# A change to a kernel

A Trainium2 kernel in raw Bass. Each change is traced through the code before it is run; then its result is given, and at the end why.

## The inputs

From the reference program:

~~~python
D_MODEL = 1024
BATCH = 1
SEQ = 512
DEPTH = 2
MEM_LEN = 256
GRID_W = 64
CHUNK = 128
Q_BLOCK = 128
EPS = 1e-6
GM_GROUPS = 4
GM_GROUP_DIM = 128
GM_WIDTH = GM_GROUPS * GM_GROUP_DIM
HEAD_DIM = 64
N_Q_HEADS = 8
N_KV_HEADS = 2
Q_PER_KV = N_Q_HEADS // N_KV_HEADS
ATT_WIDTH = N_Q_HEADS * HEAD_DIM
KV_WIDTH = N_KV_HEADS * HEAD_DIM
ROPE_THETA = 10000.0
MIX_WIDTH = GM_WIDTH + ATT_WIDTH
IN_WIDTH = 2 * GM_WIDTH + ATT_WIDTH + 2 * KV_WIDTH
SPLITS = (GM_WIDTH, 2 * GM_WIDTH, 2 * GM_WIDTH + ATT_WIDTH, 2 * GM_WIDTH + ATT_WIDTH + KV_WIDTH)
X_HEADS = 4
X_HEAD_DIM = D_MODEL // X_HEADS
N_EXPERTS = 16
EC_FACTOR = 2
EXPERT_FF = 1024
PLE_DIM = 256
N_EVEN = (DEPTH + 1) // 2
N_ODD = DEPTH // 2
RWKV_HEADS = 8
RWKV_HEAD_DIM = 64
RWKV_WIDTH = RWKV_HEADS * RWKV_HEAD_DIM
DECAY_RANK = 64
ICLR_RANK = 64
GATE_RANK = 128
RWKV_SHIFT_COLS = 3 * RWKV_WIDTH + DECAY_RANK + ICLR_RANK
RWKV_COLS = RWKV_SHIFT_COLS + GATE_RANK
RWKV_GN_EPS = 64e-5
HYENA_COLS = 3 * HYENA_WIDTH
def setup_inputs(seed=0):
    out = dict(first_inputs(seed))
    for name, value in second_inputs(seed + 1).items():
        if name != "x":
            out[name + "_2"] = value
    return out
def setup_inputs(seed=0):
    import zlib
    import numpy as np
    out = dict(_drawn_inputs(seed))
    spreads = {}
    factors = {'xattn_norm_g': 4.101,
     'mem_norm_g': 3.825,
     'rwkv_w_up_2': 2.758,
     'rwkv_a0_2': 6.008,
     'rwkv_ln_w_2': 8.0,
     'rwkv_ln_b_2': 8.0,
     'hy_f_freq_2': 2.73,
     'na_norm_2': 8.0,
     'na_q_g_2': 8.0,
     'na_k_g_2': 8.0,
     'na_rpb_2': 8.0,
     'ffn_norm_2': 4.071,
     'ffn_conv_b_2': 4.104,
     'ple_norm_2': 150.154}
    for name, (base, spread) in spreads.items():
        noise = np.random.default_rng([zlib.crc32(name.encode()), seed]).standard_normal(out[name].shape)
        drawn = base * np.exp(spread * noise) if base else spread * noise
        out[name] = jnp.asarray(drawn.astype(out[name].dtype))
    for name, factor in factors.items():
        out[name] = (out[name] * factor).astype(out[name].dtype)
    return out
~~~

## The kernel

This version passes the check below. Parts that the changes do not touch are left out, as marked.

~~~python
import math
from contextlib import ExitStack, contextmanager
import numpy as np
import concourse.bass as bass
from concourse import mybir
F32 = mybir.dt.float32
F32R = mybir.dt.float32r
U32 = mybir.dt.uint32
ALU = mybir.AluOpType
ACT = mybir.ActivationFunctionType
AX_X = mybir.AxisListType.X
P = 128
T = 512
D = 1024
KT = D // P
TT = T // P
BANK = 512
EPS = 1e-6
GRID_W = 64
MEM = 256
HEAD = 64
HALF = 64
N_EXPERTS = 16
CAP = 2 * T // N_EXPERTS
# ... lines 25 to 47 left out
    def lend(self, tiles, until, at=0):
# ... lines 49 to 71 left out
        src, cols = self.pieces[i]
# ... lines 73 to 77 left out
    def sbuf(self, ctx, name, shape, dtype=F32):
        self.made += 1
        return ctx.enter_context(self.nc.sbuf_tensor(f"{name}_{self.made}", shape, dtype))
# ... lines 81 to 88 left out
def linker(eng, sem):
    count = [0]
    def link(ins):
        count[0] += 1
        ins.then_inc(sem, 1)
        eng.wait_ge(sem, count[0])
        return ins
    return link
def piece_shapes(rows, cols, tall=KT * P, wide=SLOT_COLS):
    return [(r, min(tall, rows - r), c, min(wide, cols - c)) for c in range(0, cols, wide) for r in range(0, rows, tall)]
def col_pieces(flat, rows, cols, tall=KT * P, wide=SLOT_COLS):
    out, at = [], 0
# ... lines 101 to 110 left out
class Job:
    def __init__(self, src, rows, outs_of, evac, engine, n_tok=T, gain=None, norm=None, made_by=None, wait_made=None,
# ... lines 113 to 115 left out
        self.src, self.rows, self.outs_of, self.evac, self.engine = src, rows, outs_of, evac, engine
        self.n_tok, self.gain, self.norm, self.made_by, self.wait_made = n_tok, gain, norm, made_by, wait_made
        self.lag, self.after, self.tall, self.made_at = lag, after or {}, tall, made_at
        self.outs = [o for outs in outs_of for o in outs]
        self.bank, self.ordinal, self.whole, self.unit = ({} for _ in range(4))
class Norm:
    def __init__(self, src, tiles, inv_n, n_tok=T, by_token=False, gain=None, square_at=0, spread_at=0, root_at=None,
                 made_by=None, wait_made=None, keep=None, weight=None, eps=0):
        self.keep, self.weight, self.eps = keep, weight, eps
        self.src, self.tiles, self.inv_n, self.n_tok, self.by_token = src, list(tiles), inv_n, n_tok, by_token
# ... lines 126 to 130 left out
        self.job, self.tile0, self.ks, self.piece, self.c0, self.cols, self.outs = job, tile0, ks, piece, c0, cols, outs
# ... lines 132 to 134 left out
class Chain:
# ... lines 136 to 139 left out
    def __init__(self, K, ctx, jobs, norms, sems, slots=9, banks=8):
        self.K, self.ring, self.jobs, self.norms, self.slots, self.banks = K, K.ring, jobs, norms, slots, banks
        (self.src_hi, self.src_lo, self.src_used, self.w_hi, self.w_lo, self.ready, em_act, em_dve, self.squared,
         self.added, self.spread, self.rooted, self.inverse, self.rescaled, self.alink, self.dlink, self.plink) = sems
# ... lines 144 to 150 left out
        if any(n.keep is None for n in norms):
# ... lines 152 to 156 left out
    def lay_out(self):
# ... lines 158 to 178 left out
        for n, norm in enumerate(self.norms):
# ... lines 180 to 183 left out
            at = (norm.user.begins if norm.user else 0) + norm.spread_at
            self.units[at].spreads.append(norm)
        assert [n for x in self.units for n in x.spreads] == [n for n in self.norms if n.keep is None]
        block, holder = 0, [-1] * self.BLOCKS
# ... lines 188 to 229 left out
        inv = res = 0
# ... lines 231 to 248 left out
    def kept(self, eng, job, i):
# ... lines 250 to 324 left out
    def scalar(self, act):
        link = linker(act, self.alink)
        def weights(u):
# ... lines 328 to 332 left out
            act.copy(self.whi[:, 0:len(unit.ks), unit.slot * P:unit.slot * P + unit.cols],
                     self.ring.view(unit.piece)[:, :, unit.c0:unit.c0 + unit.cols]).then_inc(self.w_hi, 1)
        def source(t):
# ... lines 336 to 339 left out
            to, src = there(self.xhi[:, t % self.slots, 0:job.n_tok]), here(job.src(k)[:, 0:job.n_tok])
            if job.gain is None:
                act.copy(to, src).then_inc(self.src_hi, 1)
            else:
                act.activation(to, src, ACT.Copy, scale=job.gain[:, k:k + 1]).then_inc(self.src_hi, 1)
# ... lines 345 to 351 left out
        def root(norm):
            act.wait_ge(self.spread, norm.n + 1)
            if norm.n >= self.ROOTS:
# ... lines 355 to 360 left out
                act.wait_ge(self.inverse, old.inverted)
            act.activation(self.roots(norm)[0], self.K.psum[:, norm.bank % self.banks, 0:norm.n_tok], ACT.Sqrt,
                           bias=self.K.eps[:, norm.eps:norm.eps + 1], scale=norm.inv_n).then_inc(self.rooted, 1)
            if norm.user and any(norm.user.engine(i) == "act" for i in range(len(norm.user.outs))):
                act.wait_ge(self.inverse, norm.inverted)
        self.walk(weights, source, square, root, lambda unit: self.evacuate("act", act, link, unit),
                  lambda unit: self.follow("act", act, link, unit))
    def vector(self, dve):
        link = linker(dve, self.dlink)
# ... lines 370 to 390 left out
        def root(norm):
            row, col = self.roots(norm)
            dve.wait_ge(self.rooted, norm.n + 1)
            dve.reciprocal(row, row).then_inc(self.inverse, 1)
            if norm.by_token:
                dve.wait_ge(self.inverse, norm.inverted - 1)
# ... lines 397 to 406 left out
                ins.then_inc(self.inverse, 1)
            dve.wait_ge(self.inverse, norm.inverted)
# ... lines 409 to 416 left out
    def gpsimd(self, pool):
        link = linker(pool, self.plink)
        q = 0
        for norm in self.norms:
            total = norm.keep if norm.keep is not None else self.sums[:, norm.n % 2, 0:norm.n_tok]
            square = lambda q: self.square[:, q % 2, 0:norm.n_tok]
            if norm.n >= 2:
                pool.wait_ge(self.spread, norm.n - 1)
# ... lines 425 to 432 left out
    def tensor(self, pe):
# ... lines 434 to 470 left out
        def after(unit):
# ... lines 472 to 475 left out
            for norm in unit.spreads:
                pe.wait_ge(self.added, norm.added)
                bank_free(norm.bank)
                pe.matmul(self.K.psum[:, norm.bank % self.banks, 0:norm.n_tok], self.K.ones, self.sums[:, norm.n % 2, 0:norm.n_tok],
                          start=True, stop=True).then_inc(self.spread, 1)
# ... lines 481 to 500 left out
        block, sems = ctx.enter_context(stage(nc, *Chain.SEMS, *names))
# ... lines 502 to 530 left out
        ins = pe.matmul(to[:, 2 * t:2 * t + 2], src[:, t * P:(t + 1) * P], K.ones_head[:, 0:P:HALF], start=True, stop=True)
    return ins
def head_norms(K, parts, fold=False):
# ... lines 534 to 537 left out
    with ExitStack() as ctx:
        sq = K.sbuf(ctx, "squares", [P, 4, T])
        root = K.sbuf(ctx, "roots", [P, n, TT, 2])
        block, (sq_ready, sq_act, summed, root_ready, inverse, spread, scaled) = ctx.enter_context(stage(
            nc, "squares_dve", "squares_act", "squares_summed", "roots_ready", "inverse_roots_ready", "roots_spread", "scaled"))
# ... lines 543 to 559 left out
        def _(pe):
            for i, (_, _, m) in enumerate(items):
                pe.wait_ge(sq_act if i % 2 else sq_ready, i // 2 + 1)
                at = (i - first[m]) * TT * 2
                sum_heads(pe, K, K.psum[:, m, at:at + 2 * TT], sq[:, i % 4, :]).then_inc(summed, 1)
            for i, (_, _, m) in enumerate(items):
                pe.wait_ge(inverse, m + 1)
                if i >= 6:
                    pe.wait_ge(scaled, i - 5)
                spread_heads(pe, K, K.psum[:, 2 + i % 6, :], root[:, i]).then_inc(spread, 1)
        @block.vector
        def _(dve):
# ... lines 572 to 575 left out
            for m in range(len(parts)):
                dve.wait_ge(root_ready, m + 1)
                dve.reciprocal(root[:, of_part(m)], root[:, of_part(m)]).then_inc(inverse, 1)
            for i, (src, gain, _) in enumerate(items):
                dve.wait_ge(spread, i + 1)
                dve.scalar_tensor_tensor(out=src, in0=src, scalar=gain, in1=K.psum[:, 2 + i % 6, :],
                                         op0=ALU.mult, op1=ALU.mult).then_inc(scaled, 1)
def attention(K, heads, n_keys, q_of, k_of, v_of, out_of, scale, window=False):
# ... lines 584 to 588 left out
    with ExitStack() as ctx:
        prob = K.sbuf(ctx, "probs", [P, 3, n_keys])
        probT = K.sbuf(ctx, "probs_t", [P, 2, n_s, T])
        scored = K.sbuf(ctx, "biased_scores", [P, 3, n_keys]) if window else None
        st = K.sbuf(ctx, "softmax_stats", [P, 3, 4])
# ... lines 594 to 603 left out
        def _(sp):
            K.ring.feed(sp, 0)
            if window:
# ... lines 607 to 609 left out
                for h in range(nh):
                    if h >= 2:
                        sp.wait_ge(exp_done, TT * (h - 1))
# ... lines 613 to 617 left out
        def _(pe):
            def score(i):
                h, qt = divmod(i, TT)
                if i >= 3:
                    pe.wait_ge(exp_done, i - 2)
                for k in range(n_k):
                    ins = pe.matmul(ps_s(i), q_of(h, k, qt), k_of(h, k), start=k == 0, stop=k == n_k - 1)
                ins.then_inc(scores, 1)
            def turn(i):
                pe.wait_ge(prob_ready, i + 1)
                if i >= 2:
                    pe.wait_ge(turned_kept, i - 1)
                for s in range(n_s):
                    ins = pe.transpose(ps_t(i)[:, s * P:(s + 1) * P], prob[:, i % 3, s * P:(s + 1) * P], K.ident)
                ins.then_inc(turned, 1)
            def out(h):
                pe.wait_ge(turned_kept, TT * (h + 1))
                for d in range(n_d):
                    p0, o = base(h), n_d * h + d
                    if o >= 3:
                        pe.wait_ge(out_kept, o - 2)
# ... lines 639 to 641 left out
                    ins.then_inc(out_ready, 1)
# ... lines 643 to 651 left out
        def keep(dve, h):
            for d in range(n_d):
                dve.wait_ge(out_ready, n_d * h + d + 1)
# ... lines 655 to 658 left out
                dve.tensor_copy(out_of(h, d), src).then_inc(out_kept, 1)
        @block.vector
        def _(dve):
            link = linker(dve, dlink)
            def row_max(i):
                b = i % 3
                dve.wait_ge(scores, i + 1)
                src = ps_s(i)
                if window:
                    h, qt = divmod(i, TT)
# ... lines 669 to 674 left out
                dve.tensor_scalar(st[:, b, 1:2], st[:, b, 0:1], -scale, None, ALU.mult).then_inc(nmax_ready, 1)
            row_max(0)
            for i in range(n):
# ... lines 678 to 680 left out
                dve.wait_ge(exp_done, i + 1)
                link(dve.reciprocal(st[:, b, 3:4], st[:, b, 2:3]))
                dve.tensor_scalar(prob[:, b, :], prob[:, b, :], st[:, b, 3:4], None, ALU.mult)\
                    .then_inc(prob_ready, 1)
# ... lines 685 to 688 left out
        def _(act):
            def copy(i):
                act.wait_ge(turned, i + 1)
                h, qt = divmod(i, TT)
                if h >= 2 and qt == 0:
                    act.wait_ge(out_ready, n_d * (h - 1))
                act.copy(probT[:, h % 2, :, qt * P:(qt + 1) * P], ps_t(i).rearrange("p (s q) -> p s q", q=P))\
                    .then_inc(turned_kept, 1)
            def exponential(i):
                b = i % 3
                act.wait_ge(nmax_ready, i + 1)
                if i >= 3:
                    act.wait_ge(turned, i - 2)
                src = scored[:, b, :] if window else ps_s(i)
                act.activation(prob[:, b, :], src, ACT.Exp, bias=st[:, b, 1:2], scale=scale,
                               accum_out=st[:, b, 2:3]).then_inc(exp_done, 1)
# ... lines 705 to 720 left out
def paired_attention(K, pairs, q_of, k_of, v_of, out_of, roots):
    nc = K.nc
    n = pairs * TT
    with ExitStack() as ctx:
        prob = K.sbuf(ctx, "probs", [P, 3, 2, T])
        probT = K.sbuf(ctx, "probs_t", [P, 2, 2, TT, T])
        st = K.sbuf(ctx, "softmax_stats", [P, 3, 8])
        (block, (scores, dlink, nmax_ready, exp_done, prob_ready, turned, turned_kept, out_ready, out_kept)) = \
            ctx.enter_context(stage(nc, "scores_ready", "dve_link", "neg_max_ready", "exp_done", "probs_ready",
                                    "probs_turned", "turned_kept", "output_ready", "output_kept"))
        MAX, NMAX, SUM, INV = (slice(2 * i, 2 * i + 2) for i in range(4))
# ... lines 732 to 736 left out
        def _(pe):
            def score(j):
                p, qt = divmod(j, TT)
                if j >= 2:
                    pe.wait_ge(exp_done, 2 * (j - 1))
                for a in range(2):
                    ins = pe.matmul(K.psum[:, 2 * (j % 2) + a, :], q_of(p, a, qt), k_of(p, a), start=True, stop=True)
                ins.then_inc(scores, 1)
            def turn(j):
                if j:
                    pe.wait_ge(turned_kept, j)
                for a in range(2):
                    pe.wait_ge(prob_ready, 2 * j + a + 1)
                    for s in range(TT):
                        ins = pe.transpose(K.psum[:, 4 + a, s * P:(s + 1) * P], prob[:, j % 3, a, s * P:(s + 1) * P], K.ident)
                ins.then_inc(turned, 1)
            def out(j):
                p, qt = divmod(j, TT)
                mine = slice(qt * P, (qt + 1) * P)
                pe.wait_ge(turned_kept, j + 1)
                if p >= 2 and qt == 0:
                    pe.wait_ge(out_kept, p - 1)
# ... lines 759 to 762 left out
                if qt == TT - 1:
                    ins.then_inc(out_ready, 1)
# ... lines 765 to 774 left out
        def _(dve):
            link = linker(dve, dlink)
            def row_max(j):
                b = j % 3
                dve.wait_ge(scores, j + 1)
                link(dve.reduce_max(st[:, b, MAX], score_banks(j), AX_X))
                p, qt = divmod(j, TT)
                dve.tensor_tensor(st[:, b, NMAX], st[:, b, MAX], roots[:, 1, p, qt, :], ALU.mult).then_inc(nmax_ready, 1)
            def keep(p):
                dve.wait_ge(out_ready, p + 1)
                src = K.psum[:, 6 + p % 2, :]
                dve.tensor_copy(out_of(p), src).then_inc(out_kept, 1)
            row_max(0)
            row_max(1)
            for j in range(n):
                b = j % 3
                dve.wait_ge(exp_done, 2 * (j + 1))
                link(dve.reciprocal(st[:, b, INV], st[:, b, SUM]))
                for a in range(2):
                    dve.tensor_scalar(prob[:, b, a, :], prob[:, b, a, :], st[:, b, 6 + a:7 + a], None, ALU.mult)\
                        .then_inc(prob_ready, 1)
# ... lines 796 to 801 left out
        def _(act):
            def exponential(j):
                b = j % 3
                act.wait_ge(nmax_ready, j + 1)
                if j >= 3:
                    act.wait_ge(turned, j - 2)
                for a in range(2):
                    src = K.psum[:, 2 * (j % 2) + a, :]
                    act.activation(prob[:, b, a, :], src, ACT.Exp, bias=st[:, b, 2 + a:3 + a],
                                   scale=roots[:, 0, j // TT, j % TT, a:a + 1],
                                   accum_out=st[:, b, 4 + a:5 + a]).then_inc(exp_done, 1)
            def copy(j):
                p, qt = divmod(j, TT)
                act.wait_ge(turned, j + 1)
                if p >= 2 and qt == 0:
                    act.wait_ge(out_ready, p - 1)
                for a in range(2):
                    ins = act.copy(probT[:, p % 2, a, :, qt * P:(qt + 1) * P],
                                   K.psum[:, 4 + a, :].rearrange("p (s q) -> p s q", q=P))
                ins.then_inc(turned_kept, 1)
# ... lines 822 to 837 left out
def gate_and_heads(K, l, u, v, values, vv, qk, q_root, gate_gain, q_gain, k_gain, scale):
    nc = K.nc
    with ExitStack() as ctx:
# ... lines 841 to 845 left out
        st = K.sbuf(ctx, "gate_stats", [P, 3, TT])
# ... lines 847 to 863 left out
        def _(act):
# ... lines 865 to 874 left out
            act.wait_ge(turned, 1)
            link(act.copy(vv[:, :, :], K.psum[:, MIX + 3, :].rearrange("p (t f) -> p t f", f=P)))
        @block.tensor
        def _(pe):
            for t in range(TT):
                ins = pe.transpose(K.psum[:, MIX + 3, t * P:(t + 1) * P], values[:, t * P:(t + 1) * P], K.ident)
            ins.then_inc(turned, 1)
# ... lines 882 to 906 left out
            pe.wait_ge(inverse, 1)
            spread_heads(pe, K, K.psum[:, SUMS, :], roots[:, 4]).then_inc(spread, 1)
        @block.vector
        def _(dve):
# ... lines 911 to 937 left out
            dve.reciprocal(roots[:, :, :, :], roots[:, :, :, :]).then_inc(inverse, 1)
            dve.wait_ge(inverse, 1)
# ... lines 940 to 949 left out
            dve.wait_ge(spread, 1)
            dve.tensor_tensor(qk[:, 4, :], qk[:, 4, :], K.psum[:, SUMS, :], ALU.mult)
def first_half(K, l):
    nc = K.nc
    c = lambda name, n: K.cols(name, l, n)
    with ExitStack() as ctx:
        both = K.sbuf(ctx, "branches", [P, KT, T])
        u, att, o = both[:, 0:4, :], both[:, 4:8, :], both
        with ExitStack() as inner:
# ... lines 959 to 961 left out
            with ExitStack() as short:
                v = K.sbuf(short, "v", [P, TT, 512])
                values = K.sbuf(short, "values", [P, T])
                def evac(i, eng, ps, link, r):
                    if i < 4:
                        return eng.tensor_tensor(u[:, i, :], ps, r[0], ALU.mult)
                    if i < 12:
                        half, t = divmod(i - 4, TT)
# ... lines 970 to 986 left out
            rows = lambda h_: slice(HALF * (h_ % 2), HALF * (h_ % 2) + HALF)
# ... lines 988 to 1027 left out
class Experts:
    GATE, UP, TURN, ROWS, MISC = 0, 1, 2, 3, 4
    GROUP = 4
    def __init__(self, K, ctx, l, both):
        nc = K.nc
        self.K, self.l, self.both, self.ring = K, l, both, K.ring
        NE = N_EXPERTS
# ... lines 1035 to 1039 left out
    def turned(self, k):
# ... lines 1041 to 1053 left out
        K = self.K
# ... lines 1055 to 1087 left out
    def run(self):
        K, nc, ring = self.K, self.K.nc, self.K.ring
        NE, GROUP = N_EXPERTS, self.GROUP
        W = GROUP * CAP
        psum = K.psum
        with ExitStack() as ctx:
# ... lines 1094 to 1101 left out
            rows = K.sbuf(ctx, "affinities_t", [NE, T])
# ... lines 1103 to 1126 left out
            picked, scaled, spread = {}, {}, {}
# ... lines 1128 to 1139 left out
            def _(pe):
# ... lines 1141 to 1197 left out
                def put_back(e, d):
                    banks = bank(), bank()
                    if d == 0:
                        pe.wait_ge(y_kept, e + 1)
                        pe.wait_ge(misc_free, spread[e])
# ... lines 1203 to 1265 left out
            def _(act):
# ... lines 1267 to 1277 left out
                for e in range(NE):
# ... lines 1279 to 1284 left out
                    act.copy(hid_t[:, :, :], psum[:, self.TURN, :].rearrange("p (j s) -> p j s", j=4)).then_inc(hid_t_kept, 1)
                    act.wait_ge(ring.used, piece(e, 5))
                    act.copy(y_hi[:, :], psum[:, self.ROWS, :]).then_inc(y_hi_kept, 1)
            @block.vector
            def _(dve):
# ... lines 1290 to 1305 left out
                def gather_of(c):
                    at = place_t[:, :, c * GROUP:(c + 1) * GROUP].rearrange("p t (e o) -> p t e o", o=1)
# ... lines 1308 to 1321 left out
                dve.tensor_copy(rows[:, :], psum[0:NE, 7, :]).then_inc(logits_kept, 1)
# ... lines 1323 to 1426 left out
class Early:
    def __init__(self, K, hp, z, wa, lora, rest, x, w, norms, together):
        self.K, self.hp, self.z, self.wa, self.lora, self.x, self.w, self.norms = K, hp, z, wa, lora, x, w, norms
# ... lines 1430 to 1446 left out
    def mix(self, dve, n):
# ... lines 1448 to 1450 left out
        to = self.x[d][:, slot, :]
# ... lines 1452 to 1454 left out
    def low_rank(self, pe, d, bank):
        for a in range(2):
            half = slice(HALF * a, HALF * a + HALF)
# ... lines 1458 to 1478 left out
    def sums(self, pe, bank):
# ... lines 1480 to 1540 left out
def rwkv_operands(K, hp, x, w, eC, bonus, norms):
# ... lines 1542 to 1548 left out
    with stage(nc, "inverse_norms", "norms_spread", "exps_ready", "unit_keys_ready", "decays_taken", "rates_ready",
# ... lines 1550 to 1555 left out
        def _(pe):
            for d in range(2):
                pe.matmul(K.psum[:, 7 - 7 * d, :], K.ones_head, products[d], start=True, stop=True).then_inc(bon, 1)
            pe.wait_ge(inverse, 2)
            for d in range(2):
                spread_heads(pe, K, K.psum[:, 5 + d, :], norms[:, 1, d]).then_inc(spread, 1)
# ... lines 1562 to 1569 left out
            for ins in last:
                ins.then_inc(turned, 1)
        @block.scalar
        def _(act):
# ... lines 1574 to 1577 left out
            for d in range(2):
                act.wait_ge(turned, 2)
                link(act.copy(w[d][:, VT, :], K.psum[:, 1 + d, :]))
        @block.vector
        def _(dve):
            link = linker(dve, dlink)
            dve.tensor_scalar(norms[:, 0], norms[:, 0], 1e-12, None, ALU.max).then_inc(inverse, 1)
            dve.wait_ge(inverse, 1)
            dve.reciprocal(norms[:, 1], norms[:, 0]).then_inc(inverse, 1)
            dve.wait_ge(bon, 1)
            link(dve.tensor_tensor(bonus[:, hp, :], val[0], K.psum[:, 7, :], ALU.mult))
            for d in range(2):
                dve.wait_ge(spread, d + 1)
# ... lines 1591 to 1616 left out
def rwkv_chunk_matrices(K, w):
# ... lines 1618 to 1623 left out
    with stage(nc, "products_ready", "kept_dve", "kept_act", "dve_link", "level_masked") as (block, (
# ... lines 1625 to 1629 left out
        def _(pe):
            for i, (_, a, b, _) in enumerate(ops):
                if i >= 4:
                    pe.wait_ge(akept if by_act[i - 4] else kept, 2 * kept_by(i - 4) + 2)
# ... lines 1634 to 1653 left out
        def _(dve):
            link = linker(dve, dlink)
            done = 0
            for i, (slot, _, _, kind) in enumerate(ops):
                for d in range(2):
# ... lines 1659 to 1662 left out
                    dve.scalar_tensor_tensor(out=chunks(w[d][:, Y_MAT if kind == "turned" else slot, :]),
                                             in0=chunks(K.psum[:, 2 * (i % 4) + d, :]),
                                             scalar=-1.0 if slot == R1 else 1.0, in1=over_chunks(c64(K, mask)),
                                             op0=ALU.mult, op1=ALU.mult).then_inc(kept, 1)
                    done += 1
                    if kind == "turned":
                        dve.wait_ge(kept, done)
# ... lines 1670 to 1672 left out
        def _(pool):
            pool.wait_ge(kept, 2)
# ... lines 1675 to 1681 left out
def rwkv_inverses(K, w, early):
    with stage(K.nc, "level_masked", "y_ready", "y_kept", "t_updates_ready", "t_updated", "u_updates_ready",
               "u_updated", "u_begun", "dve_link", *Early.PART_1) as (block, (
                   masked, y_ready, y_kept, t_upd, t_updated, u_upd, u_updated, u_begun, dlink, *sems)):
# ... lines 1686 to 1726 left out
        def _(act):
# ... lines 1728 to 1730 left out
            for m in range(levels):
                for d in range(2):
# ... lines 1733 to 1735 left out
                    act.copy(w[d][:, Y_MAT, :], K.psum[:, d, :]).then_inc(y_kept, 1)
# ... lines 1737 to 1760 left out
def rwkv_states(K, w, eC, y, early):
    nc = K.nc
    with ExitStack() as ctx:
# ... lines 1764 to 1785 left out
        def _(pe):
            rows = lambda h: slice(HALF * h, HALF * h + HALF)
            at = lambda d, step: slice(order[d][step] * HALF, (order[d][step] + 1) * HALF)
# ... lines 1789 to 1804 left out
            def update_known(step):
                def op(d, h):
                    r, s = rows(h), at(d, step)
# ... lines 1808 to 1811 left out
            def update_solved(step):
                def op(d, h):
                    r, s = rows(h), at(d, step)
# ... lines 1815 to 1817 left out
            def output_known(step):
                def op(d, h):
                    r, s = rows(h), at(d, step)
# ... lines 1821 to 1824 left out
            def output_solved(step):
                def op(d, h):
                    r, s = rows(h), at(d, step)
# ... lines 1828 to 1845 left out
            if early:
                early.sums(pe, 3)
        @block.scalar
        def _(act):
            for step in range(NCH):
                for d in range(2):
                    s = slice(order[d][step] * HALF, (order[d][step] + 1) * HALF)
                    act.wait_ge(sa_ready, 2 * step + d + 1)
                    act.copy(w[d][:, SA_ROWS, s], K.psum[:, 2 + d, 0:HALF]).then_inc(sa_kept, 1)
# ... lines 1855 to 1881 left out
def rwkv_finish(K, y, bonus, g_up, sg, tmp):
    inv = 1.0 / HEAD
    with ExitStack() as ctx:
        scale = K.sbuf(ctx, "group_scales", [P, 4, TT, 2])
        block, (means, centred, var, root, inverse, spread, gates, dlink, squared) = ctx.enter_context(stage(
            K.nc, "means_ready", "centred", "variances_ready", "roots_ready", "inverse_roots_ready", "roots_spread",
            "gates_ready", "dve_link", "squared"))
# ... lines 1889 to 1892 left out
        def _(pe):
# ... lines 1894 to 1900 left out
            pe.wait_ge(inverse, 1)
            for t in range(4):
                spread_heads(pe, K, K.psum[:, t, :], scale[:, t]).then_inc(spread, 1)
            pe.matmul(K.psum[:, 7, :], g_up[:, 3 * P:4 * P], sg[:, :], start=True, stop=True).then_inc(gates, 1)
        @block.scalar
        def _(act):
# ... lines 1907 to 1910 left out
            act.activation(scale[:, :, :, :].rearrange("p i t h -> p (i t h)"), K.psum[:, 7, 0:8 * TT], ACT.Sqrt,
                           bias=K.eps[:, 1:2], scale=inv).then_inc(root, 1)
        @block.vector
        def _(dve):
            link = linker(dve, dlink)
            for t in range(4):
                dve.wait_ge(means, t + 1)
                dve.scalar_tensor_tensor(out=y[:, t, :], in0=K.psum[:, t, :], scalar=-inv, in1=y[:, t, :],
                                         op0=ALU.mult, op1=ALU.add).then_inc(centred, 1)
            dve.wait_ge(root, 1)
            dve.reciprocal(scale[:, :, :, :], scale[:, :, :, :]).then_inc(inverse, 1)
            dve.wait_ge(centred, 4)
            for t in range(4):
                dve.wait_ge(spread, t + 1)
# ... lines 1925 to 1941 left out
        lora, g_up, K.resets = spare[:, 0:2, :], spare[:, 2, :], spare[:, 3, :]
# ... lines 1943 to 1961 left out
class Convolution:
    def __init__(self, K, ctx, w, b, to, n, first, centred, convolved):
        self.raw = K.sbuf(ctx, "before_convolution", [P, 3, T])
        self.w, self.b, self.to, self.n, self.first = w, b, to, n, first
# ... lines 1966 to 1972 left out
    def centre(self, m, act):
        act.activation(self.to(m), self.raw[:, m % 3, :], ACT.Identity, bias=self.b[:, m:m + 1],
                       scale=self.w[1][:, m:m + 1]).then_inc(self.centred, 1)
    def sides(self, m, dve, link):
        o, src = self.to(m), self.raw[:, m % 3, :]
        dve.wait_ge(self.centred, m + 1)
        link(dve.scalar_tensor_tensor(out=o[:, 1:T], in0=src[:, 0:T - 1], scalar=self.w[0][:, m:m + 1], in1=o[:, 1:T],
                                      op0=ALU.mult, op1=ALU.add))
# ... lines 1981 to 1989 left out
def signal_and_filter(K, v, x1, st, taps, squares, tables):
    nc = K.nc
    with ExitStack() as ctx:
# ... lines 1993 to 2000 left out
        block, (landed, decay_landed, tables_landed, gated, turned, kept, product, reduced, sines, made, decayed, squared,
                dlink) = ctx.enter_context(stage(
                    nc, "network_landed", "decay_landed", "tables_landed", "signal_gated", "signal_turned", "signal_kept",
                    "product_ready", "argument_reduced", "sine_ready", "taps_ready", "taps_decayed", "taps_squared",
                    "dve_link"))
# ... lines 2006 to 2014 left out
        half = lambda h: slice(HALF * h, HALF * h + HALF)
        @block.tensor
        def _(pe):
            pe.wait_ge(landed, 16)
            for h in range(2):
                mine = slice(HALF * h, HALF * h + F_EMB)
                ins = pe.matmul(K.psum[half(h), 0, 0:T // 2], ws[mine, 0, :], feats[mine, :], start=True, stop=True)
            ins.then_inc(product, 1)
            pe.wait_ge(gated, 1)
            for t in range(TT):
                odd, j = divmod(t, 2)
                for c in range(4):
                    src = halves_of_tokens(v[:, c, :])[:, odd, j * P:(j + 1) * P]
                    ins = pe.transpose(K.psum[:, 4 + t, c * P:(c + 1) * P], src, K.ident)
                ins.then_inc(turned, 1)
            for i in (1, 2):
                pe.wait_ge(sines, i)
                for h in range(2):
                    ins = pe.matmul(K.psum[half(h), i, 0:T // 2], ws[half(h), i, :], hid[half(h), :], start=True, stop=True)
                ins.then_inc(product, 1)
            pe.wait_ge(sines, 3)
            pe.wait_ge(kept, TT)
            for j in range(2):
                for a in range(2):
                    for odd in range(2):
                        pe.matmul(K.psum[:, 4 * j + 2 * a + odd, :], hid[half(odd), j * P:(j + 1) * P], w4[half(odd), a, :],
# ... lines 2041 to 2045 left out
        def _(act):
            for i in range(3):
                act.wait_ge(reduced, i + 1)
                act.activation(hid[:, :], arg[:, :], ACT.Sin).then_inc(sines, 1)
                if i == 0:
                    for t in range(TT):
                        act.wait_ge(turned, t + 1)
                        act.copy(st[:, t, :], K.psum[:, 4 + t, :]).then_inc(kept, 1)
# ... lines 2054 to 2057 left out
        def _(dve):
            link = linker(dve, dlink)
# ... lines 2060 to 2092 left out
def filtered_signal(K, v, x0, st, taps, squares, tables, out):
    nc = K.nc
    dft, idft = tables
    with ExitStack() as ctx:
# ... lines 2097 to 2100 left out
        block, (ready, even_kept, odd_kept, products_made, summed, root, biased, sums_ready, dlink) = ctx.enter_context(stage(
            nc, "sums_ready", "even_kept", "odd_kept", "products_made", "squares_summed", "root_ready", "signal_biased",
            "result_ready", "dve_link"))
        both = lambda f, b, a: spec[:, f, b, a]
# ... lines 2105 to 2108 left out
        def _(pe):
            def sums(f, a, b):
# ... lines 2111 to 2120 left out
            for f in range(2):
                for a in range(2):
                    for b in range(2):
                        sums(f, a, b)
# ... lines 2125 to 2144 left out
        def _(act):
            for i in range(8):
# ... lines 2147 to 2149 left out
                act.copy(even[:, i % 4, :], K.psum[:, 2 * (i % 4), :]).then_inc(even_kept, 1)
                if i < 4:
                    act.activation(v[:, i, :], v[:, i, :], ACT.Copy, scale=K.cols("hy_bias_2", 0, 4)[:, i:i + 1])\
                        .then_inc(biased, 1)
# ... lines 2154 to 2156 left out
        def _(dve):
            link = linker(dve, dlink)
# ... lines 2159 to 2179 left out
            link(dve.reciprocal(scale[:, 1, :], scale[:, 0, :]))
            dve.wait_ge(biased, 4)
# ... lines 2182 to 2192 left out
        st = K.sbuf(ctx, "signal_by_token", [P, TT, 512])
# ... lines 2194 to 2196 left out
def ffn_jobs(K, ctx, l, hidden, made_by, centred, convolved, gelu_done, multiplied):
# ... lines 2198 to 2201 left out
    def centre(C, i, act, link):
        g, j = divmod(i, 4)
        C.kept(act, up, i)
        if i >= 6:
            g_old, j_old = divmod(i - 6, 4)
# ... lines 2207 to 2212 left out
    def multiply(C, i, dve, link):
        for m in conv.ripe(i):
            conv.sides(m, dve, link)
            g, j = divmod(m, 4)
# ... lines 2217 to 2226 left out
               wait_made=lambda C, eng, k: eng.wait_ge(multiplied, k + 1), **residual(K))
    return [up, down], norm
def embedding_jobs(K, l, p, pp, g, down, gate_done, embedded):
    proj = Job(lambda k: p[:, k, :], 256, [columns_of(D)], lambda i, act, ps, link, r: act.copy(pp[:, i, :], ps),
               lambda i: "act", wait_made=lambda C, eng, k: eng.wait_ge(K.p_landed, 16 * (l + 1)))
    def sigmoid(C, i, act, link):
        C.kept(act, gate, i)
        act.activation(g[:, i, :], g[:, i, :], ACT.Sigmoid).then_inc(gate_done, 1)
    def embed(C, i, dve, link):
        dve.wait_ge(gate_done, i + 1)
        C.kept(dve, proj, i)
        link(dve.tensor_tensor(g[:, i, :], pp[:, i, :], g[:, i, :], ALU.mult))
        dve.tensor_tensor(K.x[:, i, :], K.x[:, i, :], g[:, i, :], ALU.add).then_inc(embedded, 1)
    norm = Norm(stream(K), range(KT), 1.0 / D, made_by=lambda k: (down, k))
    gate = Job(stream(K), D, [feature(), feature()],
               lambda i, dve, ps, link, r: dve.tensor_tensor(g[:, i, :], ps, r[0], ALU.mult), lambda i: "dve",
               gain=K.cols("ple_norm_2", l, KT), norm=norm, made_by=norm.made_by,
               after={"act": sigmoid, "dve": embed})
    return [proj, gate], norm
def by_columns(a):
    return a.rearrange("p (c r) -> p r c", c=GRID_W)
def by_rows(a):
    return a.rearrange("p (r c) -> p c r", c=GRID_W)
def near_attention(K, q, k, v, pairs=8):
    nc = K.nc
    n = pairs * TT
    W = 2 * P
    rows = lambda a: slice(HALF * a, HALF * a + HALF)
    key_tiles = lambda qt: (qt, qt + 1) if qt < TT - 1 else (0, TT - 1)
    with ExitStack() as ctx:
# ... lines 2257 to 2267 stand in the diff
            K.ring.feed(sp, 0)
            for p in range(pairs):
                if p >= 2:
                    sp.wait_ge(biased, 2 * TT * (p - 1))
                sp.dma_start(table[:, p % 2], K.dram["na_bias"][p].rearrange("q (c a k) -> q c a k", c=2, a=2))\
                    .then_inc((landed0, landed1)[p % 2], 16)
        @block.tensor
        def _(pe):
            def score(j):
                p, qt = divmod(j, TT)
                if j >= 2:
                    pe.wait_ge(biased, 2 * (j - 1))
                for a in range(2):
                    tiles = k[rows(a), p, :].rearrange("p (s t) -> p s t", t=P)
                    keys = tiles[:, qt:qt + 2, :] if qt < TT - 1 else tiles[:, 0:TT:TT - 1, :]
                    ins = pe.matmul(K.psum[:, 2 * (j % 2) + a, 0:W], q[rows(a), p, qt * P:(qt + 1) * P], keys,
                                    start=True, stop=True)
# ... lines 2285 to 2302 stand in the diff
                                        v[:, tile, (2 * p + a) * HEAD:(2 * p + a + 1) * HEAD],
                                        probT[:, p % 2, qt, a, s, :], start=s == 0, stop=s == 1)
                if qt == TT - 1:
                    ins.then_inc(out_ready, 1)
            score(0)
            score(1)
            for j in range(n):
                if j + 2 < n:
                    score(j + 2)
                turn(j)
                if j:
                    out(j - 1)
# ... lines 2315 to 2321 stand in the diff
                dve.wait_ge(scores, j + 1)
# ... lines 2323 to 2328 stand in the diff
                                             op0=ALU.add, op1=ALU.max, accum_out=st[:, b, a:a + 1]).then_inc(biased, 1)
# ... lines 2330 to 2353 stand in the diff
            def exponential(j):
                b = j % 4
                act.wait_ge(nmax_ready, j + 1)
                for a in range(2):
                    act.activation(prob[:, b, a, :], prob[:, b, a, :], ACT.Exp, bias=st[:, b, 2 + a:3 + a],
                                   accum_out=st[:, b, 4 + a:5 + a]).then_inc(exp_done, 1)
            def copy(j):
                p, qt = divmod(j, TT)
                act.wait_ge(turned, j + 1)
# ... lines 2363 to 2374 stand in the diff
    near_attention(K, q, k, v)
def second_block(K):
    nc = K.nc
    names = ("centred", "convolved", "gelu_done", "multiplied", "gate_done", "embedded")
    with ExitStack() as ctx:
        arena = K.sbuf(ctx, "second_block_tiles", [P, 24, T])
        u, ya, hidden, pp, g = arena[:, 0:12, :], arena[:, 12:16, :], arena[:, 0:FT, :], arena[:, 0:8, :], arena[:, 8:16, :]
        q, k, v = arena[:, 8:16, :], arena[:, 16:24, :], arena[:, 0:8, :].rearrange("p (t a) b -> p t (a b)", t=TT)
        with ExitStack() as inner:
            z = K.sbuf(inner, "z_rwkv", [P, 14, T])
            with ExitStack() as short:
                def split_in(centred, convolved):
                    conv = Convolution(K, short, [K.cols("hy_short_w_2", i, 12) for i in range(3)],
                                       K.cols("hy_short_b_2", 0, 12), lambda m: u[:, m, :], 12, 14, centred, convolved)
                    def evac(i, dve, ps, link, r):
                        if i >= 14:
                            return conv.scale(i, dve, ps, r)
                        return dve.tensor_tensor(z[:, i, :], ps, r[0], ALU.mult)
                    def centre(C, i, act, link):
                        if i >= 14:
                            C.kept(act, C.jobs[0], i)
                            conv.centre(i - 14, act)
                    def sides(C, i, dve, link):
                        for m in conv.ripe(i):
                            conv.sides(m, dve, link)
                    norm = Norm(stream(K), range(KT), 1.0 / D, spread_at=2, weight=K.final_weight, eps=3)
                    final = Norm(stream(K), range(KT), 1.0 / D, gain=K.cols("final_norm_g", 0, KT), square_at=2, spread_at=6,
                                 root_at=7)
                    final.is_source = True
                    return [Job(stream(K), D, [feature()] * 6 + [feature(256)], evac, lambda i: "dve",
# ... lines 2405 to 2412 left out
        with ExitStack() as inner:
            p = K.sbuf(inner, "p", [P, 2, T])
            def keep_qkv(i, eng, ps, link, r):
                cut = lambda a: a.rearrange("p (c r) -> p c r", c=GRID_W)
                if i < 2 * KT:
# ... lines 2418 to 2420 left out
                    to = cut(q[:, i, :])
                    eng.tensor_tensor(to[:, GRID_W - 8:, :], cut(ps)[:, 0:8, :], root[:, 0:8, :], ALU.mult)
                    return eng.tensor_tensor(to[:, 0:GRID_W - 8, :], cut(ps)[:, 8:, :], root[:, 8:, :], ALU.mult)
                quarter, t = divmod(i - 2 * KT, TT)
                return eng.activation(v[:, t, quarter * 256:quarter * 256 + 256], ps, ACT.Copy, scale=r[1][:, t:t + 1])
            def upto_attention(*sems):
# ... lines 2427 to 2431 left out
                qkv = Job(stream(K), D, [feature()] * 4 + [by_token(TT)] * 2, keep_qkv,
                          lambda i: "dve" if i < 2 * KT else "act", gain=K.cols("na_norm_2", 0, KT), norm=of_na,
                          made_by=of_na.made_by, wait_made=of_na.wait_made,
                          view=(by_columns, lambda a: a.rearrange("p (r c) -> p r c", c=GRID_W)))
# ... lines 2436 to 2454 left out
def column_layout():
    at, out = 0, {}
    for name, layers, n in (
# ... lines 2458 to 2466 left out
        out[name] = (at, n)
        at += layers * n
    return out, at
def build(nc, dram, out):
    K = Core()
    K.nc, K.dram, K.out = nc, dram, out
    layout, n_cols = column_layout()
    with ExitStack() as ctx:
        K.psum = ctx.enter_context(nc.psum_tensor("psum", [P, 8, BANK], F32))
        K.x = ctx.enter_context(nc.sbuf_tensor("x", [P, KT, T], F32))
# ... lines 2477 to 2480 left out
        K.final_gain, K.final_weight = final[:, 0, :], final[:, 1, :]
        K.ident, K.ones, K.ones_head, K.swap = (const[:, i * P:(i + 1) * P] for i in range(4))
        K.const = const
        K.eps = eps
        def column(name, l, n):
            at, per = layout[name]
            return cols[:, at + l * per:at + l * per + n]
        K.cols = column
        K.rwkv_landed = ctx.enter_context(nc.semaphore("rwkv_weights_landed"))
        K.p_landed = ctx.enter_context(nc.semaphore("embedding_landed"))
        K.mem_landed = ctx.enter_context(nc.semaphore("memory_landed"))
        K.stored = ctx.enter_context(nc.semaphore("result_stored"))
        first_pieces, second_pieces = weight_pieces(dram)
        K.ring = Ring(nc, ctx, first_pieces + second_pieces, RING, RING_1 + LENT)
# ... lines 2495 to 2553 left out
def rope_tables():
    rows = T // GRID_W
    row = np.repeat(np.arange(rows, dtype=np.float32), GRID_W)
    col = np.tile(np.arange(GRID_W, dtype=np.float32), rows)
# ... lines 2558 to 2579 left out
def layouts(a):
# ... lines 2581 to 2593 left out
    def put(name, l, v):
        at, n = layout[name]
        cols[:, at + l * n:at + (l + 1) * n] = v.reshape(n, P).T
# ... lines 2597 to 2614 left out
def near_bias(rpb):
    def table(q_cols, k_cols):
        c, r = (x.ravel()[:, None] for x in np.meshgrid(q_cols, np.arange(8), indexing="ij"))
        kc, kr = (x.ravel()[None, :] for x in np.meshgrid(k_cols, np.arange(8), indexing="ij"))
        first = np.clip(c - 8, 0, GRID_W - 16)
# ... lines 2620 to 2622 left out
    edges = table(np.r_[GRID_W - 8:GRID_W, 0:8], np.r_[0:16, GRID_W - 16:GRID_W])
    both = np.stack([inner, edges]).reshape(2, 8, 2, P, 2 * P)
# ... lines 2625 to 2681 left out
~~~

## The check

Each version is built for the chip and then run in the instruction-level simulator with its race detector on. The run must end, and the outputs must be finite and agree with the reference within bounds. A version can fail by a data race, a semaphore race, a deadlock, NaN or inf, wrong values, a read of memory that it has not written, or a refusal by the build. The simulator fills memory that was never written with NaN and refuses most reads of bytes that still belong to an earlier tile.

## Change 1, to the kernel above

~~~diff
--- before.py
+++ after.py
@@ -2257,11 +2257,14 @@
         prob = K.sbuf(ctx, "probs", [P, 4, 2, W])
         probT = K.sbuf(ctx, "probs_t", [P, 2, TT, 2, 2, P])
         st = K.sbuf(ctx, "softmax_stats", [P, 4, 8])
+        sums = K.sbuf(ctx, "unscaled_output", [P, 2, T])
         table = K.sbuf(ctx, "bias_tables", [P, 2, 2, 2, W])
-        (block, (scores, dlink, biased, nmax_ready, exp_done, prob_ready, turned, turned_kept, out_ready, out_kept,
+        (block, (scores, biased, nmax_ready, exp_done, inverse, turned, kept_act, kept_dve, out_ready, out_copied, out_kept,
                  landed0, landed1)) = ctx.enter_context(stage(
-                     nc, "scores_ready", "dve_link", "scores_biased", "neg_max_ready", "exp_done", "probs_ready",
-                     "probs_turned", "turned_kept", "output_ready", "output_kept", "bias_landed0", "bias_landed1"))
+                     nc, "scores_ready", "scores_biased", "neg_max_ready", "exp_done", "inverse_sums_ready",
+                     "probs_turned", "turned_kept_act", "turned_kept_dve", "output_ready", "output_copied", "output_kept", "bias_landed0",
+                     "bias_landed1"))
+        kept = kept_act, kept_dve
         MAX, NMAX, SUM, INV = (slice(2 * i, 2 * i + 2) for i in range(4))
         @block.sync
         def _(sp):
@@ -2285,18 +2288,23 @@
                 ins.then_inc(scores, 1)
             def turn(j):
                 if j >= 2:
-                    pe.wait_ge(turned_kept, j - 1)
+                    pe.wait_ge(kept[j % 2], j // 2)
                 for a in range(2):
-                    pe.wait_ge(prob_ready, 2 * j + a + 1)
+                    pe.wait_ge(exp_done, 2 * j + a + 1)
                     for s in range(2):
                         at = (2 * a + s) * P
                         ins = pe.transpose(K.psum[:, 4 + j % 2, at:at + P], prob[:, j % 4, a, s * P:(s + 1) * P], K.ident)
                 ins.then_inc(turned, 1)
             def out(j):
                 p, qt = divmod(j, TT)
-                pe.wait_ge(turned_kept, j + 1)
                 if p >= 2 and qt == 0:
                     pe.wait_ge(out_kept, p - 1)
+                pe.wait_ge(inverse, j + 1)
+                at = W + qt % 2 * P
+                for a in range(2):
+                    pe.matmul(K.psum[rows(a), 2 * (p % 2) + qt // 2, at:at + P],
+                              st[:, j % 4, 6 + a:7 + a].to_broadcast([P, HALF]), K.ident, start=True, stop=True)
+                pe.wait_ge(kept[j % 2], j // 2 + 1)
                 for s, tile in enumerate(key_tiles(qt)):
                     for a in range(2):
                         ins = pe.matmul(K.psum[rows(a), 6 + p % 2, qt * P:(qt + 1) * P],
@@ -2315,7 +2323,6 @@
             out(n - 1)
         @block.vector
         def _(dve):
-            link = linker(dve, dlink)
             def row_max(j):
                 b = j % 4
                 p, qt = divmod(j, TT)
@@ -2323,6 +2330,7 @@
                 dve.wait_ge((landed0, landed1)[p % 2], 16 * (p // 2 + 1))
                 if j >= 4:
                     dve.wait_ge(turned, j - 3)
+                    dve.wait_ge(inverse, j - 3)
                 for a in range(2):
                     dve.tensor_tensor_reduce(out=prob[:, b, a, :], in0=K.psum[:, 2 * (j % 2) + a, 0:W],
                                              in1=table[:, p % 2, qt // (TT - 1), a, :], scale=1.0, scalar=-3.0e38,
@@ -2330,24 +2338,35 @@
                 dve.wait_ge(biased, 2 * (j + 1))
                 dve.tensor_scalar(st[:, b, NMAX], st[:, b, MAX], -1.0, None, ALU.mult).then_inc(nmax_ready, 1)
             def keep(p):
-                dve.wait_ge(out_ready, p + 1)
-                src = K.psum[:, 6 + p % 2, :].rearrange("p (c r) -> p c r", c=GRID_W)
+                dve.wait_ge(out_copied, p + 1)
+                src = sums[:, p % 2, :].rearrange("p (c r) -> p c r", c=GRID_W)
                 to = by_rows(q[:, p, :])
-                dve.tensor_copy(to[:, 8:, :], src[:, 0:GRID_W - 8, :])
-                dve.tensor_copy(to[:, 0:8, :], src[:, GRID_W - 8:, :]).then_inc(out_kept, 1)
+                half = GRID_W // 2
+                for c0, c1, at in ((0, half, 8), (half, GRID_W - 8, 8 + half), (GRID_W - 8, GRID_W, 0)):
+                    share = K.psum[:, 2 * (p % 2) + c0 // half, W:].rearrange("p (c r) -> p c r", c=half)
+                    ins = dve.tensor_tensor(to[:, at:at + c1 - c0, :], src[:, c0:c1, :], share[:, c0 % half:c0 % half + c1 - c0, :],
+                                            ALU.mult)
+                ins.then_inc(out_kept, 1)
+            def copy(j):
+                p, qt = divmod(j, TT)
+                dve.wait_ge(turned, j + 1)
+                if p >= 2 and qt == 1:
+                    dve.wait_ge(out_ready, p - 1)
+                dve.tensor_copy(probT[:, p % 2, qt].rearrange("p a s q -> p (a s q)"), K.psum[:, 4 + j % 2, :])\
+                    .then_inc(kept_dve, 1)
             row_max(0)
             row_max(1)
             for j in range(n):
                 b = j % 4
                 dve.wait_ge(exp_done, 2 * (j + 1))
-                link(dve.reciprocal(st[:, b, INV], st[:, b, SUM]))
-                for a in range(2):
-                    dve.tensor_scalar(prob[:, b, a, :], prob[:, b, a, :], st[:, b, 6 + a:7 + a], None, ALU.mult)\
-                        .then_inc(prob_ready, 1)
+                dve.reciprocal(st[:, b, INV], st[:, b, SUM]).then_inc(inverse, 1)
                 if j + 2 < n:
                     row_max(j + 2)
-                if j % TT == 2 and j // TT >= 1:
+                if j % 2 == 0 and j:
+                    copy(j - 1)
+                if j % TT == 3 and j // TT >= 1:
                     keep(j // TT - 1)
+            copy(n - 1)
             keep(pairs - 1)
         @block.scalar
         def _(act):
@@ -2363,12 +2382,21 @@
                 if p >= 2 and qt == 0:
                     act.wait_ge(out_ready, p - 1)
                 act.copy(probT[:, p % 2, qt].rearrange("p a s q -> p (a s q)"), K.psum[:, 4 + j % 2, :])\
-                    .then_inc(turned_kept, 1)
+                    .then_inc(kept_act, 1)
+            def copy_out(p):
+                act.wait_ge(out_ready, p + 1)
+                if p >= 2:
+                    act.wait_ge(out_kept, p - 1)
+                act.copy(sums[:, p % 2, :], K.psum[:, 6 + p % 2, :]).then_inc(out_copied, 1)
             exponential(0)
             for j in range(n):
                 if j + 1 < n:
                     exponential(j + 1)
-                copy(j)
+                if j % 2 == 0:
+                    copy(j)
+                if j % TT == 2 and j // TT >= 1:
+                    copy_out(j // TT - 1)
+            copy_out(pairs - 1)
 def neighbourhood(K, q, k, v):
     head_norms(K, [([a[:, t, :] for t in range(KT)], K.cols(g, 0, 1)) for a, g in ((q, "na_q_g_2"), (k, "na_k_g_2"))],
                fold=True)
~~~

### Trace

1. The hunks, in order.
 - Declarations: adds `sums` [P, 2, T]. Drops `dlink`, `prob_ready` and `turned_kept`; adds `inverse`, `kept_act`, `kept_dve` and `out_copied`.
 - Tensor: `turn` waits on `kept[j % 2]` and `exp_done`. `out` adds two matmuls of the inverse sums into banks 0 to 3, columns 256 to 511.
 - Vector `row_max`: adds `inverse >= j - 3`.
 - Vector `keep` and `copy`: `keep` multiplies `sums` by the PSUM shares, and `copy` takes odd j. The scaling of `prob` is removed.
 - Scalar: `copy` takes even j, and `copy_out` moves bank 6+p%2 to `sums`.

2. Names and space. Thirteen names are unpacked and thirteen strings are passed. `sums` takes 2 x 512 x 4 = 4096 bytes per partition. The ring size stands in omitted lines, so no total can be formed.

3. Is the new matmul legal and its value right? lhsT is `st[:, j % 4, 6 + a:7 + a].to_broadcast([P, HALF])`, 128 partitions by 64 columns in SBUF. rhs is the 128 x 128 identity. The output [64, 128] is inv[n] in every row, on partitions `rows(a)`, as wanted. Both operands are fp32 and the output is PSUM.

4. Do the share indices match in `keep`? half = 32, and 32 x 8 = 256 tokens per bank. qt 0 and 1 go to bank 2*(p%2) at columns 256 and 384; qt 2 and 3 go to the next bank. Ranges (0,32), (32,56), (56,64) read banks +0, +1, +1 at column offsets 0, 0, 24, and land at 8, 40, 0. The removed copies had the same mapping. Each `tensor_tensor` has one PSUM input, so the one-PSUM-input limit is kept.

5. Does dropping the scaling alter the result? Each query's sum is constant along its output column, so multiplying after the value matmul is equivalent. The accumulated sum is finite and nonzero, since the row maximum gives exp(0) = 1.

6. `st` and `prob` reuse. `row_max(4)` overwrites slot 0 after `turned >= 1` and `inverse >= 1`, so the transpose and the reciprocal of item 0 are done. Could reciprocal(4) overwrite INV before the share matmul of item 0 reads it? reciprocal(4) follows `row_max(4)`, which waits `scores >= 5`. score(4) is issued in tensor trip 2, after out(0) in trip 1. MATMULs complete in program order on TensorE, per the Trainium skill's TensorE page, so the read is finished.

7. Turned banks. turn(2) waits `kept_act >= 1` (copy 0); turn(3) waits `kept_dve >= 1` (copy 1, vector trip 2). out(31) waits `kept_dve >= 16`: even trips 2 to 30 give 15, and the final `copy(n - 1)` gives the sixteenth. The counts meet. `probT` is guarded by `out_ready >= p - 1` at qt 0 on scalar and at qt 1 on vector, which covers qt 3 in queue order.

8. Can it deadlock? Vector trip 6 does `row_max(8)`, needing score(8) in tensor trip 6, behind out(4), which needs `kept_act >= 3`: copy(4) after exponential(5), whose maximum comes in vector trip 3. keep(0) in vector trip 7 needs `out_copied >= 1`, from scalar trip 6. That needs nmax 8 (vector trip 5) and `turned >= 7`. out(8) in tensor trip 9 waits `out_kept >= 1`, from vector trip 7. keep(6) at j = 31 needs copy_out(6) from scalar trip 30. copy_out(7) waits `out_kept >= 6`, given in trip 27. No cycle appears.

9. Reuse of shares and `sums`. Shares for p = 2 are written after `out_kept >= 1`, thus after keep(0) read banks 0 and 1. copy_out(2) waits the same value. Bytes are ordered here.

10. Do the share matmuls keep clear of the score banks in use? Scores of j occupy banks 2*(j%2)+a, columns 0 to 255, read by `tensor_tensor_reduce`. Columns are disjoint, so no byte is shared. But the Trainium skill's PSUM page says two engines on one bank and 32-partition quadrant at once collide even at disjoint columns, with no arbitration, and that PSUM must be guarded by bank.

11. First trips. Tensor trip 1 runs score(3) (`biased >= 4`), turn(1) (`exp_done >= 4`), then out(0) with `inverse >= 1`. It writes bank 0, columns 256 to 383. Vector trip 0 increments `inverse` to 1 and goes straight on to `row_max(2)`, which reads banks 0 and 1, columns 0 to 255, on all 128 partitions. Of the tensor engine it needs only `scores >= 3`, from trip 0. Does anything make out(0) follow `row_max(2)`? `biased >= 4` covers items 0 and 1; `exp_done >= 4` covers exponential(1), needing nmax 2; `inverse >= 1` comes before `row_max(2)`. Nor does `row_max(2)` wait for out(0). The write and the read of bank 0 are unordered.

12. Is overlap plausible in time? exponential(1) takes two activations after exponential(0), while the vector engine spends a reciprocal and then two 256-element reductions. out(0) can start as soon as exponential(1) and turn(1) end, in or near those reductions.

13. A middle trip. Vector trip 7 runs keep(0), reading bank 0 and bank 1, columns 256 to 511. Tensor trip 8 runs score(10) into banks 0 and 1, waiting only `biased >= 18`, supplied by `row_max(8)` in vector trip 6. Tensor reaches it after out(6) in trip 7, which needs `inverse >= 7`. Thus score(10) may write while keep(0) reads. The last keep(7) has no later scores.

14. Does score's `start=True` harm stored shares? It clears written-bits over the bank, not data; no share or score accumulates across matmuls. The bank 6/7 accumulation is untouched by these starts. Values survive.

15. Weighing. Byte order, counts and arithmetic hold. The fault is the bank sharing: first out(0) against `row_max(2)` in bank 0, then score(10) against keep(0). No semaphore separates either pair, and the check counts a PSUM bank conflict as a data race. The other printed PSUM uses followed here (scores, turned banks, outputs) hand over a bank by semaphore. The doubt is whether the detector works by bank or only by bytes; by bytes alone the version would pass. The forecast is a data race at bank level, first in the opening trips.

Verdict before the run: it fails with a data race (chance of passing: 36 in 100).

### Result

The version failed with a data race.

~~~text
PsumBankConflict: PSUM bank conflict (core 0): PE WRITE(psum) and the earlier DVE READ(psum) both use PSUM bank 0, partitions 0-31, and nothing orders them: the earlier instruction is DVE instruction #2264 and engine PE is only synchronized with DVE instructions through #2263.
Prior Instruction I-27323 : DVE TENSOR_TENSOR_REDUCE_ADD_MAX wait:S[bias_landed0]>=16 out=[dt.float32@probs_204_set+1024:[[2048, 128], [1, 256]], dt.float32@softmax_stats_206_set+16:[[32, 128], [1, 1]]] in=[dt.float32@psum_set:[[4096, 128], [1, 256]], dt.float32@bias_tables_208_set:[[2048, 128], [1, 256]], -300000000000000000000000000000000000000, 1] isa_opcode=174 verify=True op_name=TENSOR_TENSOR_REDUCE_ADD_MAX rd1_en=True subdim=0 shape=CustomDveShape.TTSS imm2=0.0 row=2 perf_max=0 stateful=False 
Current Instruction I-26750 :  PE Matmult wait:S[inverse_sums_ready]>=1 out=[dt.float32@psum_set+256:[[4096, 64], [1, 128]]] in=[dt.float32@constants_set:[[1280, 128], [1, 128]], dt.float32@softmax_stats_206_set+6:[[32, 128], [0, 64]]] start_tensor_calc=True stop_tensor_calc=True tile_size=(128, 64) tile_position=(0, 0) 
~~~

## Trying a fix

Step 11 found it: PE's I-26750 is out(0)'s share matmul, bank 0, columns 256 on; DVE's #2264 is `row_max(2)`, while `inverse` covers only #2263. Step 13's pair is alike. Repair: write shares into bank 6+p%2 after `copy_out`, from inverses kept two pairs deep.

~~~diff
--- before.py
+++ after.py
@@ -2259,10 +2259,11 @@
         st = K.sbuf(ctx, "softmax_stats", [P, 4, 8])
         sums = K.sbuf(ctx, "unscaled_output", [P, 2, T])
+        inv = K.sbuf(ctx, "inverse_sums", [P, 2, TT, 2])
         table = K.sbuf(ctx, "bias_tables", [P, 2, 2, 2, W])
         (block, (scores, biased, nmax_ready, exp_done, inverse, turned, kept_act, kept_dve, out_ready, out_copied, out_kept,
-                 landed0, landed1)) = ctx.enter_context(stage(
+                 landed0, landed1, shared)) = ctx.enter_context(stage(
                      nc, "scores_ready", "scores_biased", "neg_max_ready", "exp_done", "inverse_sums_ready",
                      "probs_turned", "turned_kept_act", "turned_kept_dve", "output_ready", "output_copied", "output_kept", "bias_landed0",
-                     "bias_landed1"))
+                     "bias_landed1", "shares_ready"))
         kept = kept_act, kept_dve
         MAX, NMAX, SUM, INV = (slice(2 * i, 2 * i + 2) for i in range(4))
@@ -2296,13 +2297,16 @@
                         ins = pe.transpose(K.psum[:, 4 + j % 2, at:at + P], prob[:, j % 4, a, s * P:(s + 1) * P], K.ident)
                 ins.then_inc(turned, 1)
+            def share(p):
+                pe.wait_ge(inverse, TT * (p + 1))
+                pe.wait_ge(out_copied, p + 1)
+                for qt in range(TT):
+                    for a in range(2):
+                        ins = pe.matmul(K.psum[rows(a), 6 + p % 2, qt * P:(qt + 1) * P],
+                                        inv[:, p % 2, qt, a:a + 1].to_broadcast([P, HALF]), K.ident, start=True, stop=True)
+                ins.then_inc(shared, 1)
             def out(j):
                 p, qt = divmod(j, TT)
                 if p >= 2 and qt == 0:
                     pe.wait_ge(out_kept, p - 1)
-                pe.wait_ge(inverse, j + 1)
-                at = W + qt % 2 * P
-                for a in range(2):
-                    pe.matmul(K.psum[rows(a), 2 * (p % 2) + qt // 2, at:at + P],
-                              st[:, j % 4, 6 + a:7 + a].to_broadcast([P, HALF]), K.ident, start=True, stop=True)
                 pe.wait_ge(kept[j % 2], j // 2 + 1)
                 for s, tile in enumerate(key_tiles(qt)):
@@ -2321,5 +2325,8 @@
                 if j:
                     out(j - 1)
+                if j % TT == 3 and j // TT >= 1:
+                    share(j // TT - 1)
             out(n - 1)
+            share(pairs - 1)
         @block.vector
         def _(dve):
@@ -2340,12 +2347,10 @@
             def keep(p):
                 dve.wait_ge(out_copied, p + 1)
+                dve.wait_ge(shared, p + 1)
                 src = sums[:, p % 2, :].rearrange("p (c r) -> p c r", c=GRID_W)
                 to = by_rows(q[:, p, :])
-                half = GRID_W // 2
-                for c0, c1, at in ((0, half, 8), (half, GRID_W - 8, 8 + half), (GRID_W - 8, GRID_W, 0)):
-                    share = K.psum[:, 2 * (p % 2) + c0 // half, W:].rearrange("p (c r) -> p c r", c=half)
-                    ins = dve.tensor_tensor(to[:, at:at + c1 - c0, :], src[:, c0:c1, :], share[:, c0 % half:c0 % half + c1 - c0, :],
-                                            ALU.mult)
-                ins.then_inc(out_kept, 1)
+                share = K.psum[:, 6 + p % 2, :].rearrange("p (c r) -> p c r", c=GRID_W)
+                dve.tensor_tensor(to[:, 8:, :], src[:, 0:GRID_W - 8, :], share[:, 0:GRID_W - 8, :], ALU.mult)
+                dve.tensor_tensor(to[:, 0:8, :], src[:, GRID_W - 8:, :], share[:, GRID_W - 8:, :], ALU.mult).then_inc(out_kept, 1)
             def copy(j):
                 p, qt = divmod(j, TT)
@@ -2360,5 +2365,5 @@
                 b = j % 4
                 dve.wait_ge(exp_done, 2 * (j + 1))
-                dve.reciprocal(st[:, b, INV], st[:, b, SUM]).then_inc(inverse, 1)
+                dve.reciprocal(inv[:, j // TT % 2, j % TT, :], st[:, b, SUM]).then_inc(inverse, 1)
                 if j + 2 < n:
                     row_max(j + 2)
~~~

Banks 0 to 3 return to scores alone. Bank 6+p%2 passes by semaphore from `out` to `copy_out`, `share`, `keep` and pair p+2. `share(0)` stands in tensor trip 7; its copy comes in scalar trip 6 and `keep(0)` in vector trip 7, so no cycle appears. `keep` precedes reuse of the inverses. The risks are 64 more bytes per partition against an unseen budget, one more semaphore, and a second hidden fault; all look small. Chance of passing: 87 in 100.

The patched version passed the check.

The pass confirms that the shares no longer meet the score reads, and that the tile and semaphore added fit; the patched version was not run on a chip. The patch cures the fault. It gives up writing the shares as each item finishes: `share(p)` holds the tensor queue until `copy_out(p)` is done. `keep`'s wait on `out_copied` is now implied by `shared`. No other printed place needs mending.

## Why change 1 failed

The rule is the Trainium skill's PSUM page: two engines must be kept apart by bank and quadrant, not by address. Before the change only scores used banks 0 to 3 here, and `score(j)` waited `biased` >= 2 * (j - 1), so each reduction had finished before its bank was rewritten. A chip is harmed too when the two overlap: the page measured error 1004 and wrong reads even at disjoint columns.

The trace in hindsight. The forecast was right. Step 11 decided it, and step 10 had supplied the bank rule.

The result settles the doubt in step 15: the checker orders PSUM by bank and partitions, not by bytes alone. The overlap in time that step 12 weighed did not have to be shown, since the message complains that nothing orders the pair.

Step 13's second fault was not reached by the failing run, yet recounts correctly: `biased` >= 18 comes from vector trip 6, before `keep(0)` in trip 7. The patched version lacks it, because `keep` reads bank 6+p%2, which no score uses. Step 2 left the space total open on omitted lines; the patched version fits with 64 bytes per partition more.

To carry over. When a change puts a matmul output into unused columns of a PSUM bank that another engine uses, check that semaphores, directly or through a chain, or a barrier that drains both engines, order the write, and the later reads of it, against every access by a different engine to that bank and quadrant, whether that access comes before or after.
